# A change to a kernel

A Trainium2 kernel in Tile. Each change is traced through the code before it is run; then its result is given, and at the end why.

## The inputs

From the reference program:

~~~python
D_MODEL = 1024
BATCH = 1
SEQ = 512
DEPTH = 2
GRID_W = 64
CTX_LEN = 256
D_CONV = 512
CONV_K = 31
D_SSD = 512
SSD_HEADDIM = 64
SSD_HEADS = D_SSD // SSD_HEADDIM
SSD_GROUPS = 2
SSD_STATE = 128
SSD_CONV_K = 5
SSD_CHUNK = 128
D_BC = SSD_GROUPS * SSD_STATE
D_XBC = D_SSD + 2 * D_BC
D_MIX = D_CONV + D_SSD
D_IN = 2 * D_CONV + D_SSD + D_XBC + 2 * SSD_HEADS
MOE_GROUPS = 4
MOE_PER_GROUP = 4
N_EXPERTS = MOE_GROUPS * MOE_PER_GROUP
MOE_TOPK = 2
EXPERT_FF = 256
RMS_EPS = 1e-6
LN_EPS = 1e-5
kernel_name = "hymba_conformer_ssd_hmoe_prefix_dit"
_drawn_inputs = setup_inputs
def setup_inputs(seed: int = 0) -> dict:
    key = jax.random.key(seed)
    ks = iter(jax.random.split(key, 40))
    f32 = jnp.float32
    def nrm(shape, scale):
        return scale * jax.random.normal(next(ks), shape, f32)
    def gain(shape):
        return 1.0 + nrm(shape, 0.02)
    dt0 = jnp.exp(jax.random.uniform(next(ks), (DEPTH, 2, SSD_HEADS), f32,
                                     math.log(1e-3), math.log(1e-1)))
    return {
        "x": nrm((BATCH, SEQ, D_MODEL), 1.0),
        "c": nrm((BATCH, D_MODEL), 1.0),
        "ctx": nrm((BATCH, CTX_LEN, D_MODEL), 1.0),
        "c_ctx": nrm((D_MODEL,), 1.0),
        "w_ada": nrm((DEPTH, D_MODEL, 6 * D_MODEL), 0.5 * D_MODEL ** -0.5),
        "b_ada": nrm((DEPTH, 6 * D_MODEL), 0.02),
        "g_mix": gain((DEPTH, D_MODEL)),
        "g_ffn": gain((DEPTH, D_MODEL)),
        "w_in": nrm((DEPTH, D_MODEL, D_IN), D_MODEL ** -0.5),
        "conv_w": nrm((DEPTH, CONV_K, D_CONV), CONV_K ** -0.5),
        "conv_b": nrm((DEPTH, D_CONV), 0.02),
        "conv_ln_g": gain((DEPTH, D_CONV)),
        "conv_ln_b": nrm((DEPTH, D_CONV), 0.02),
        "ssd_conv_w": nrm((DEPTH, SSD_CONV_K, D_XBC), SSD_CONV_K ** -0.5),
        "ssd_conv_b": nrm((DEPTH, D_XBC), 0.02),
        "dt_bias": dt0 + jnp.log(-jnp.expm1(-dt0)),
        "a_log": jnp.log(jax.random.uniform(next(ks), (DEPTH, 2, SSD_HEADS), f32, 1.0, 16.0)),
        "d_skip": gain((DEPTH, SSD_HEADS)),
        "ssd_norm_g": gain((DEPTH, D_SSD)),
        "w_out": nrm((DEPTH, D_MIX, D_MODEL), D_MIX ** -0.5),
        "w_router_group": nrm((DEPTH, D_MODEL, MOE_GROUPS), D_MODEL ** -0.5),
        "b_router_group": nrm((DEPTH, MOE_GROUPS), 0.01),
        "w_router_expert": nrm((DEPTH, D_MODEL, N_EXPERTS), D_MODEL ** -0.5),
        "b_router_expert": nrm((DEPTH, N_EXPERTS), 0.01),
        "w_gate": nrm((DEPTH, N_EXPERTS, D_MODEL, EXPERT_FF), D_MODEL ** -0.5),
        "w_up": nrm((DEPTH, N_EXPERTS, D_MODEL, EXPERT_FF), D_MODEL ** -0.5),
        "w_down": nrm((DEPTH, N_EXPERTS, EXPERT_FF, D_MODEL), EXPERT_FF ** -0.5),
        "g_final": gain((D_MODEL,)),
    }
def setup_inputs(seed=0):
    import zlib
    import numpy as np
    out = dict(_drawn_inputs(seed))
    spreads = {}
    factors = {'ctx': 3.786,
     'c_ctx': 3.158,
     'g_mix': 3.989,
     'g_ffn': 3.431,
     'conv_b': 4.487,
     'conv_ln_g': 7.657,
     'conv_ln_b': 6.524,
     'ssd_conv_b': 4.738,
     'd_skip': 64.0,
     'ssd_norm_g': 6.37,
     'b_router_group': 8.0,
     'b_router_expert': 8.0,
     'g_final': 9.855}
    for name, (base, spread) in spreads.items():
        noise = np.random.default_rng([zlib.crc32(name.encode()), seed]).standard_normal(out[name].shape)
        drawn = base * np.exp(spread * noise) if base else spread * noise
        out[name] = jnp.asarray(drawn.astype(out[name].dtype))
    for name, factor in factors.items():
        out[name] = (out[name] * factor).astype(out[name].dtype)
    return out
~~~

## The kernel

This version passes the check below. Parts that the changes do not touch are left out, as marked.

~~~python
from contextlib import ExitStack, contextmanager
import concourse.bass as bass
import concourse.tile as tile
from concourse import mybir
from concourse.bass import ds
from concourse._compat import with_exitstack
F32 = mybir.dt.float32
F32R = mybir.dt.float32r
BF = mybir.dt.bfloat16
I32 = mybir.dt.int32
AF = mybir.ActivationFunctionType
OP = mybir.AluOpType
AX = mybir.AxisListType
PSUM = bass.MemoryType.PSUM
DRAM = bass.MemoryType.DRAM
P = 128
D = 1024
NL, NX = 512, 256
NT = NL + NX
K8 = 8
NE = 16
# ... lines 22 to 24 left out
NS = 3
CAPS = (([128] * NS, [208, 176, 160, 160, 144, 128, 112, 96, 96, 80, 80, 64, 48]),
        ([96] * NS, [160, 128, 112, 112, 96, 80, 80, 72, 72, 48, 48, 40, 40]))
ON_POOL = (2,)
MAXOV = (12, 11)
def bcast(src, offset, ap):
    return bass.AP(tensor=src.tensor, offset=src.offset + offset, ap=ap)
# ... lines 32 to 48 stand in the diff
                  w_in, conv_w, conv_b, conv_ln_g, conv_ln_b, ssd_conv_w, ssd_conv_b, dt_bias, a_log,
                  d_skip, ssd_norm_g, w_out, w_rg, b_rg, w_re, b_re, w_gate, w_up, w_down, g_final,
                  out, dbg=None, stop=None):
    nc = tc.nc
    dbg = dbg or (lambda *a: None)
    V, G, S, T = nc.vector, nc.gpsimd, nc.scalar, nc.tensor
    const = ctx.enter_context(tc.tile_pool(name="const", bufs=1))
    main = ctx.enter_context(tc.tile_pool(name="main", bufs=1))
    sml = ctx.enter_context(tc.tile_pool(name="sml", bufs=2))
    psum = ctx.enter_context(tc.tile_pool(name="psum", bufs=2, space=PSUM))
    dram = ctx.enter_context(tc.tile_pool(name="dram", bufs=1, space=DRAM))
    @contextmanager
    def behind(*inss):
        with ExitStack() as st:
            for ins in inss:
                st.enter_context(tc.issue_after(ins.ins))
            yield
    def mm_tile():
        return psum.tile([P, 1024], F32, name="mm")
    def tp_tile():
        return psum.tile([P, 512], F32, name="tp")
    def sm_tile():
        return psum.tile([P, 512], F32, name="sm")
    def chunk(src, i):
        return src[i * P:(i + 1) * P, :].rearrange("p (s f) -> p s f", s=2)
    def halves(t):
        return t.rearrange("p (s f) -> p s f", s=2)
    def load_x():
        t = main.tile([P, 2, 6, 512], F32, name="bigA")
        for src, c0, c1 in ((x, 0, 4), (ctxt, 4, 6)):
# ... lines 79 to 87 left out
    X = load_x()
    ones = const.tile([P, P], F32, name="ones")
# ... lines 90 to 92 left out
    def tri(name, pat, cm, op, dt=F32):
        t = const.tile([P, P], dt, name=name)
        G.affine_select(out=t, in_=ones, pattern=[[pat, P]], compare_op=op, fill=0.0, base=0,
                        channel_multiplier=cm)
# ... lines 97 to 110 left out
    G.affine_select(out=sel8, in_=ones[:, 0:8].rearrange("p (j s) -> p j s", s=2),
                    pattern=[[-32, 4], [-1, 2]], compare_op=OP.is_equal, fill=0.0, base=0,
                    channel_multiplier=1)
    selsum = const.tile([P, 20], F32, name="selsum")
    tmp4 = startp.tile([P, 4, 20], F32, name="tmp4")
    G.affine_select(out=tmp4, in_=ones[:, 0:80].rearrange("p (j s) -> p j s", s=20),
                    pattern=[[-32, 4], [-1, 20]], compare_op=OP.is_equal, fill=0.0, base=0,
                    channel_multiplier=1)
    V.tensor_reduce(selsum, tmp4.rearrange("p j s -> p s j"), axis=AX.X, op=OP.add)
    iota128 = const.tile([P, P], F32, name="iota128")
    G.iota(iota128, pattern=[[1, P]], base=0, channel_multiplier=0, allow_small_or_imprecise_dtypes=True)
    tokid = const.tile([P, 2, 6], F32, name="tokid")
    G.iota(tokid[:, 0], pattern=[[0, 6]], base=0, channel_multiplier=1, allow_small_or_imprecise_dtypes=True)
    G.iota(tokid[:, 1], pattern=[[1, 6]], base=0, channel_multiplier=0, allow_small_or_imprecise_dtypes=True)
    zrow = const.tile([P, 8], F32, name="zrow")
    V.memset(zrow, 0.0)
    w4 = const.tile([P, 4], F32, name="w4")
    for j in range(4):
        G.memset(w4[:, j:j + 1], float(8 >> j))
    exp0 = const.tile([P, 1], F32, name="exp0")
    S.activation(exp0, zrow[:, 0:1], AF.Exp)
    lg = const.tile([P, 6, 20], F32, name="lg")
    mhalf = const.tile([P, 8], F32, name="mhalf")
    V.memset(mhalf, -0.5)
    def columns(rows, n, name, pool=const):
        ps = sm_tile()
        T.transpose(ps[:, :n], rows, ident[:n, :n])
# ... lines 138 to 143 left out
    cstat = const.tile([P, K8, 16, 2], F32, name="cstat")
    V.tensor_copy(cstat, csil.rearrange("p (s k) -> p k s", s=2)[:, :, None, :].to_broadcast([P, K8, 16, 2]))
    start_stack.close()
    dtb = const.tile([P, 2, 16], F32, name="dtb")
    alog = const.tile([P, 2, 16], F32, name="alog")
    dsk = const.tile([P, 2, 8], F32, name="dsk")
    rb = const.tile([P, 2, 2, 20], F32, name="rb")
    wr = const.tile([P, 2, K8, 32], F32, name="wr")
# ... lines 152 to 164 stand in the diff
            nc.sync.dma_start(out=prow[off:off + n, :], in_=src.rearrange("l (k p) -> (l k) p", p=P))
        nc.sync.dma_start(out=prow[40:120, :], in_=ssd_conv_w.rearrange("l t (k p) -> (l t k) p", p=P))
        cwrow = main.tile([124, 2, P], F32, name="t4", bufs=8)
        nc.sync.dma_start(out=cwrow, in_=conv_w.rearrange("l t (k p) -> (t k) l p", p=P))
        nc.sync.dma_start(out=dtb.rearrange("p l e -> p (l e)"), in_=bcast(dt_bias, 0, [[0, P], [1, 32]]))
        nc.sync.dma_start(out=alog.rearrange("p l e -> p (l e)"), in_=bcast(a_log, 0, [[0, P], [1, 32]]))
# ... lines 171 to 179 left out
        for rows, dst in ((prow, pcol), (cwrow[:, 0], cwcol[0]), (cwrow[:, 1], cwcol[1])):
            n = dst.shape[1]
            ps = sm_tile()
            T.transpose(ps[:, :n], rows, ident[:n, :n])
# ... lines 184 to 188 left out
    def ada_steps(l, t):
        bt = main.tile([P, 512], F32, name="ad", bufs=3)
# ... lines 191 to 193 left out
            gm = main.tile([P, 512], F32, name="ad", bufs=3)
# ... lines 195 to 201 left out
            w = main.tile([P, 2048], F32, name="wraw", bufs=3)
# ... lines 203 to 227 left out
        if t > 0:
            ad = dram.tile([P, 512], F32, name=f"ada{l}{t}")
# ... lines 230 to 243 left out
    def row_bcast(l, *which, tile=None):
        r = main.tile([P, 2, 2, 512], F32, name="wraw", bufs=3) if tile is None else tile
        for i, (t, jj, s) in enumerate(which):
            nc.sync.dma_start(out=r[:, i], in_=bcast(adad[l, t], (64 * jj + s) * 512,
                                                     [[0, P], [32 * 512, 2], [1, 512]]))
        return [r[:, i] for i in range(len(which))]
# ... lines 250 to 256 left out
    def sumsq(src, ss, i):
        junk = main.tile([P, D], F32, name="t4", bufs=8)
        S.activation(halves(junk), src, AF.Square, accum_out=ss[:, i:i + 1])
    def big(q, dt=F32R):
        ts = (main.tile([P, K8, NL], dt, name=f"HL{q}"), main.tile([P, K8, NX], dt, name=f"HC{q}"))
        return lambda k, a, b: ts[0][:, k, a:b] if a < NL else ts[1][:, k, a - NL:b - NL]
    def modulate(src, n, hi, lo, scale, bias, mode):
        t = main.tile([P, 512], F32, name="ad", bufs=3)
# ... lines 265 to 269 left out
        (G if mode == 2 else V).tensor_sub(lo, t[:, :n], hi)
    def xcol(X, i, k):
        return X[:, k // 4, i, (k % 4) * P:(k % 4 + 1) * P]
    def norm_in(X, begin):
        ss = sml.tile([P, 8], F32, name="ss")
        for c0, c1, t0, t1, s in streams:
            for i in range(c0, c1):
                sumsq(X[:, :, i, :], ss, i)
            r = rstd_of(ss[:, c0:c1], c1 - c0, D, RMS_EPS)
            for i in range(c0, c1):
                V.tensor_scalar(X[:, :, i, :], X[:, :, i, :], r[:, i - c0:i - c0 + 1], None, op0=OP.mult)
        st = ExitStack()
        raw = st.enter_context(tc.tile_pool(name="rawp", bufs=1)).tile([P, K8, NT], F32, name="raw")
        for c0, c1, t0, t1, s in streams:
            for k in range(K8):
                ps = tp_tile()
                for i in range(c0, c1):
                    T.transpose(ps[:, (i - c0) * P:(i - c0 + 1) * P], xcol(X, i, k), ident)
                (S.copy if k % 2 else V.tensor_copy)(raw[:, k, t0:t1], ps[:, :t1 - t0])
        for _ in ada_steps(0, 0):
            pass
        begin()
        params()
        hh, hl = big(0), big(1)
        for k in range(K8):
            for d0, d1, s in ((0, NL, 0), (NL, NT, 1)):
                modulate(raw[:, k, d0:d1], d1 - d0, hh(k, d0, d1), hl(k, d0, d1),
# ... lines 297 to 306 stand in the diff
            d = main.tile([P, P], F32, name="diag", bufs=2)
            V.tensor_scalar(d, ident, r[:, 0:1], None, op0=OP.mult)
            dg.append(d)
        d0, d1, s = i0 * P, (i0 + 2) * P, i0 // 4
        for k in range(0, K8, 2):
            if i0 == 0:
                if k % 4 == 0:
                    pm = mm_tile()
                ps = pm[:, k % 4 * 256:k % 4 * 256 + 512]
            else:
                ps = (sm_tile if i0 == 2 and k >= 4 else tp_tile)()
            for j in range(4):
                T.matmul(ps[:, j * P:(j + 1) * P], xcol(X, i0 + j % 2, k + j // 2), dg[j % 2], start=True, stop=True)
            t = main.tile([P, 512], F32, name="ad", bufs=3)
            V.tensor_scalar(t[:, 0:256], ps[:, 0:256], gain1(1, k, s), shift1(1, k, s), op0=OP.mult, op1=OP.add)
            S.activation(t[:, 256:512], ps[:, 256:512], AF.Identity, scale=gain1(1, k + 1, s), bias=shift1(1, k + 1, s))
            t, ks = t.rearrange("p (k t) -> p k t", k=2), slice(k, k + 2)
            S.copy(h[0](ks, d0, d1), t)
            (G if s else V).tensor_sub(h[1](ks, d0, d1), t, h[0](ks, d0, d1))
    def load_w(src, c0, n, extra=None):
        kper = 8 if n == P else 4
        w = n + (0 if extra is None else 16)
        ts = []
        for k0 in range(0, K8, kper):
            t = main.tile([P, kper, w], F32, name="wp", bufs=2)
            r = src[k0 * P:(k0 + kper) * P]
            nc.sync.dma_start(out=t[:, :, :n], in_=r[:, c0:c0 + n].rearrange("(k p) n -> p k n", p=P))
            if extra is not None:
# ... lines 335 to 342 left out
            hi = main.tile([P, kper, t.shape[2]], F32R, name="t4", bufs=8)
            lo = main.tile([P, kper, t.shape[2]], F32R, name="t4", bufs=8)
# ... lines 345 to 348 left out
    def weights(reqs, eng, first=()):
        raw = [load_w(*reqs[0])]
        nxt = None
        for i in range(len(reqs)):
            cur = nxt if nxt is not None else split_w(raw.pop(0), (*first, eng)[0])
            nxt = None
            if i + 1 < len(reqs):
                raw.append(load_w(*reqs[i + 1]))
                nxt = split_w(raw.pop(0), (*first[i + 1:], eng)[0])
            yield cur
    def mm3(dst, k, lh, ll, rh, rl):
        T.matmul(dst, lh, rh, start=(k == 0), stop=False)
        T.matmul(dst, lh, rl, start=False, stop=False)
        T.matmul(dst, ll, rh, start=False, stop=(k == K8 - 1))
    cts = (4, 5, 0, 1, 2, 3, 6, 7)
    def in_weights(l):
# ... lines 365 to 371 left out
        return weights(reqs, G, (V, V, V, V) if l else ())
    slotc = const.tile([P, 2, 6], I32, name="slotc")
    for l in range(2):
        last = l == 1
        stream = nxt_stream if last else in_weights(0)
        first = []
        if l == 0:
            hh, hl = norm_in(X, lambda: first.append(next(stream)))
            queue.extend(ada_steps(*lt) for lt in ((0, 1), (0, 2), (1, 0)))
# ... lines 381 to 388 stand in the diff
        mixp = mix_stack.enter_context(tc.tile_pool(name=f"mix{l}", bufs=1, reuse_waits="tile"))
        def vtile():
            t = mixp.tile([P, 4, NT], F32, name="v")
            return [t[:, i] for i in range(4)]
        vt = vtile()
        for n, b in (("Y", 3), ("t2", 2)):
# ... lines 395 to 399 left out
        def proj_T(wh, wl, full):
            ps = mm_tile()
            for k in range(K8):
                for t0, t1 in ((0, NL), (NL, NT))[:2 if full else 1]:
                    mm3(ps[:, t0:t1], k, wh(k, 0, P), wl(k, 0, P),
                        hh(k, t0, t1), hl(k, t0, t1))
            return ps
        ng = NL if last else NT
        for i in range(4):
            wh, wl = first.pop() if first else next(stream)
            ps = proj_T(wh, wl, not last)
            S.activation(vt[i][:, :ng], ps[:, :ng], AF.Sigmoid)
            ada_fill(1)
            wh, wl = next(stream)
# ... lines 414 to 420 stand in the diff
        def z_chunk(half, i, wh, wl):
            n = 272 if half == 0 else 256
            only_dt = last and i >= 4
            if only_dt and half == 1:
                return
            a = 256 if only_dt else 0
            ps = mm_tile() if half else tp_tile()
            for k in range(K8):
                mm3(ps[:, a:n], k, hh(k, i * P, (i + 1) * P), hl(k, i * P, (i + 1) * P),
                    wh(k, a, n), wl(k, a, n))
            if half:
                V.tensor_copy(zs[:, i, 256:512], ps[:, 0:256])
            elif not only_dt:
                S.activation(zs[:, i, 0:256], ps[:, 0:256], AF.Silu)
            if half == 0:
# ... lines 436 to 443 left out
        spt = main.tile([P, 512], F32, name="ad", bufs=3)
        u, den, s2, hn = [spt[:, 96 * j:96 * j + 96] for j in range(4)]
        V.tensor_scalar(den, f96(dtr), -1.0, None, op0=OP.mult)
        V.tensor_tensor(den, den, f96(dtr), op=OP.min)
        S.activation(u, den, AF.Exp)
        V.tensor_scalar(den, u, 2.0, None, op0=OP.add)
# ... lines 450 to 457 left out
        V.scalar_tensor_tensor(f96(dts), f96(dtr), 0.0, hn, op0=OP.max, op1=OP.add)
        V.tensor_mul(dA, dts, av[:, l].rearrange("p (d h) -> p d h", d=2)[:, :, None, :].to_broadcast([P, 2, 6, 8]))
        cumd = dram.tile([96, P], F32, name=f"cumd{l}")
        def decays():
# ... lines 462 to 469 left out
            pt = tp_tile()
            T.transpose(pt[0:96, 0:P], f96(ncum), ident)
            cumT = main.tile([P, 512], F32, name="ad", bufs=3)
# ... lines 473 to 480 left out
        def xbc_tile(ct):
# ... lines 482 to 484 left out
            xpt = main.tile([P, 776], F32, name="t4", bufs=8)
# ... lines 486 to 492 left out
            xa = main.tile([P, 772], F32, name="t4", bufs=8)
# ... lines 494 to 502 left out
            for t0, t1, a0 in segs:
# ... lines 504 to 510 left out
                if ct < 4:
                    pt = tp_tile()
# ... lines 513 to 515 left out
                    c0 = t0 // P
# ... lines 517 to 537 left out
        def fill(n):
# ... lines 539 to 627 left out
        sng = main.tile([P, 512], F32, name="ad", bufs=3)
        nc.sync.dma_start(out=sng, in_=bcast(ssd_norm_g, l * 512, [[0, P], [1, 512]]))
        Sb, Sa, Sc = [main.tile([P, 4, 512], F32, name="wraw", bufs=3) for _ in range(3)]
# ... lines 631 to 634 left out
        for c in (4, 5, 0, 3, 1, 2):
            xw = main.tile([P, 2, 512], F32, name="t4", bufs=8)
            G.tensor_mul(v4(xw), hview(xs[:, c, :])[:, None].to_broadcast([P, 2, NH, 64]), both(ex[:, 1], c, 64))
            pt = tp_tile()
# ... lines 639 to 652 left out
        for i in range(1, 5):
            for d in range(2):
                c0, c1 = chain[d][i - 1], chain[d][i]
# ... lines 656 to 662 left out
        prev = ({5: 4, 0: 5, 1: 0, 2: 1, 3: 2}, {4: 5, 3: 4, 2: 3, 1: 2, 0: 1})
        def prep(c):
            for d in range(2):
# ... lines 666 to 668 left out
                G.affine_select(out=e, in_=e, pattern=[[0, NH], [(1, -1)[d], P]],
                                compare_op=OP.is_ge, fill=-1e30, base=0, channel_multiplier=(-1, 1)[d])
# ... lines 671 to 695 left out
        def inside(c, Y):
# ... lines 697 to 704 left out
            py = tp_tile()
# ... lines 706 to 713 left out
        def turn_y(c, Y):
            pt = tp_tile()
# ... lines 716 to 718 left out
            ks = slice(4, 8)
            S.copy(mh(ks, c * P, (c + 1) * P), p3)
            V.tensor_sub(ml(ks, c * P, (c + 1) * P), p3, mh(ks, c * P, (c + 1) * P))
        for _ in ln:
            pass
        mh, ml = big(0), big(1)
        act_streams = streams[:1 if last else 2]
        def out_weights(n4):
            raw, hi, lo = [], [], []
            if n4 == 2:
                t2 = main.tile([P, 2, 4, 256], F32R, name="wraw", bufs=3)
            for h in range(2):
                raw.append(main.tile([P, 4, 256], F32, name="wp", bufs=2))
                nc.sync.dma_start(out=raw[h], in_=w_out[l][512 * h:512 * h + 512, 256 * n4:256 * n4 + 256]
                                  .rearrange("(k p) n -> p k n", p=P))
            for h in range(2):
# ... lines 735 to 738 left out
                else:
                    hi.append(main.tile([P, 4, 256], F32R, name="t4", bufs=8))
                    lo.append(main.tile([P, 4, 256], F32R, name="t4", bufs=8))
# ... lines 742 to 755 left out
            t = main.tile([P, 2, 256], F32, name="ad", bufs=3)
# ... lines 757 to 760 left out
        X1 = xz
# ... lines 762 to 774 left out
        ws, units, Ys = {}, [], {}
# ... lines 776 to 796 left out
        nchk = 4 if last else 6
# ... lines 798 to 800 left out
        hTs = [main.tile([P, 4, 256], F32, name="t4", bufs=8) for _ in range(2)]
        class Pair:
# ... lines 803 to 805 left out
                    x = [main.tile([P, D], F32, name="wp", bufs=2) for _ in range(2)]
# ... lines 807 to 811 left out
            def scale(self, n):
                h, f0, f1 = ((0, 0, 512), (1, 0, 256), (1, 256, 512))[n]
                for j, x in enumerate(self.x):
                    xc = X1[:, h, self.i0 + j, f0:f1]
                    V.tensor_mul(x[h][:, f0:f1], xc, self.gr[:, h, f0:f1])
                    junk = main.tile([P, 512], F32, name="ad", bufs=3)
# ... lines 818 to 828 left out
            def logits(self, n):
                if n == 0:
                    self.pg = sm_tile()
                hT = hTs[min(n, 1)]
                for k in ((0, 2), (4,), (6,))[n]:
                    pt = tp_tile()
# ... lines 835 to 839 left out
                    for j in (k % 4, k % 4 + 1):
                        T.matmul(self.pg[32 * j:32 * j + 32, 0:256], wr[:, l, k // 4 * 4 + j, :], hT[:, j, :],
                                 start=(k < 4), stop=(k >= 4))
            def finish(self):
                lT = main.tile([P, 512], F32, name="ad", bufs=3)
                self.last_copy = S.copy(lT[:, 0:256], self.pg[:, 0:256])
                pt = tp_tile()
                for j in range(2):
                    T.matmul(pt[:, j * 20:(j + 1) * 20], lT[:, j * P:(j + 1) * P], selsum, start=True, stop=True)
                for j in range(2):
                    V.scalar_tensor_tensor(lg[:, self.i0 + j, :], pt[:, j * 20:(j + 1) * 20], self.r[:, j:j + 1],
                                           rb[:, l, self.i0 // 4, :], op0=OP.mult, op1=OP.add)
        pr = None
        for i0 in order[::2]:
            out_proj(2, ws[2], i0)
            if pr is not None:
# ... lines 856 to 858 left out
            pr = Pair(i0)
            pr.scale(0)
            pr.logits(0)
            out_proj(3, ws[3], i0)
            pr.scale(1)
            pr.logits(1)
            pr.scale(2)
            pr.norm()
        mix_stack.close()
# ... lines 868 to 875 stand in the diff
        nc.sync.dma_start(out=ysl[nrow:nrow + 1, :].rearrange("o (p k) -> (o p) k", p=P), in_=zrow)
        def part(m, q):
            if m % 2 == 0 or q == 0:
                j = q if m % 2 == 0 else 0
                if m % 2 == 0:
                    t, td = main.tile([P, 4096], F32R, name=f"HL{q}"), main.tile([P, 2048], F32R, name=f"HC{q}")
                    gu = [t[:, 0:2048], t[:, 2048:4096]]
                else:
                    gu = [main.tile([P, 2048], F32R, name="wraw", bufs=3) for _ in range(2)]
                    td = main.tile([P, 2048], F32R, name="wraw", bufs=3)
# ... lines 886 to 893 stand in the diff
            n = src.shape[1] // 2
            nc.sync.dma_start(out=t.rearrange("p (k f) -> p k f", k=n), in_=src[:, n * (j % 2):n * (j % 2) + n, :])
            return t
        raw, parts, gu, dn = {}, {}, {}, {}
        raw[0] = [load_piece(0, j) for j in range(6)]
        before = moep.tile([P, 16, 16], F32, name="before")
        G.affine_select(out=before, in_=ones[:, 0:1, None].to_broadcast([P, 16, 16]), pattern=[[1, 16], [-1, 16]],
                        compare_op=OP.is_gt, fill=0.0, base=0, channel_multiplier=0)
        if last:
            grow = row_bcast(l, (2, 1, 0), tile=X1[:, :, 4:5, :].rearrange("p h c f -> p c h f"))
            nc.sync.dma_start(out=X1[:, :, 5, :], in_=bcast(g_final, 0, [[0, P], [512, 2], [1, 512]]))
# ... lines 905 to 907 left out
        def rt(name, *shape, dt=F32):
            return moep.tile([P, *shape], dt, name=name)
        C = nchk
# ... lines 911 to 914 left out
        def largest(out, vals):
            V.tensor_reduce(out, vals, axis=AX.X, op=OP.max)
# ... lines 917 to 930 left out
        V.scalar_tensor_tensor(keyg, ge, 0.0, w4c, op0=OP.is_ge, op1=OP.mult)
        V.scalar_tensor_tensor(key1, el, 0.0, w4e, op0=OP.is_ge, op1=OP.mult)
        largest(m1, key1)
        largest(mg, keyg)
        V.tensor_tensor(oh1, key1, bce(m1), op=OP.is_equal)
        V.tensor_tensor(ohg, keyg, bc4(mg), op=OP.is_equal)
# ... lines 937 to 939 left out
        V.scalar_tensor_tensor(key2, key2, 0.0, w4e, op0=OP.is_ge, op1=OP.mult)
        largest(m2, key2)
        V.tensor_tensor(oh2, key2, bce(m2), op=OP.is_equal)
# ... lines 943 to 957 left out
        V.tensor_reduce(den, egx, axis=AX.X, op=OP.add)
        S.activation(ev.rearrange("p c g -> p (c g)"), v2, AF.Exp)
        V.tensor_mul(ev, ev, ohg)
        V.tensor_reduce(vs, ev, axis=AX.X, op=OP.add)
# ... lines 962 to 986 left out
        idx0, cw0 = rt("idx0", NS, dt=I32), rt("cw0", NS)
        for e in range(NS):
            RK = main.tile([P, C, P], BF, name="t4", bufs=8)
            V.tensor_tensor(RK, iota128[:, None, :].to_broadcast([P, C, P]),
                            R[:, :, e:e + 1].to_broadcast([P, C, P]), op=OP.is_equal)
            pt = sm_tile()
            for c in range(2 * C):
                T.matmul(pt[:, 0:5], RK[:, c % C, :], TW[:, c, e, :], start=(c == 0), stop=(c == 2 * C - 1))
            routed = token_weight(pt, 1, idx0[:, e:e + 1], cw0[:, e:e + 1])
        def split_load(i, engs, nxt, pieces=range(6)):
            if pieces[0] == 0:
                parts[i] = [part(i, q) for q in range(2)]
                gu[i], dn[i] = [p[0] for p in parts[i]], [p[1] for p in parts[i]]
                raw[i + 1] = []
            for j in pieces:
                r, eng = raw[i][j], engs[j]
                hi, lo = [p[0][j // 2][:, j % 2 * D:(j % 2 + 1) * D] if j < 4 else p[1][j % 2] for p in parts[i]]
                S.copy(hi, r)
                eng.tensor_sub(lo, r, hi)
                if nxt is not None:
                    raw[i + 1].append(load_piece(nxt, j))
        gathered = []
        def gather(icol, n=P):
            xg = main.tile([P, D], F32, name="t4", bufs=8)
            gathered.append(G.indirect_dma_start(out=xg[:n], out_offset=None, in_=h2d,
                                                 in_offset=bass.IndirectOffsetOnAxis(ap=icol[:n], axis=0)))
            return xg
        def turned(xg, n=P):
            xg3 = xg.rearrange("t (p k) -> t k p", k=K8)
            for h in range(2):
                pt = tp_tile()
                for k in range(4):
                    T.transpose(pt[:, k * P:k * P + n], xg3[:n, 4 * h + k, :], ident[:n, :n])
                yield slice(4 * h, 4 * h + 4), pt.rearrange("p (k t) -> p k t", k=4)[:, :, :n]
        def turn(xg, n):
            xh, xl = [main.tile([P, K8, P], F32R, name="t4", bufs=8)[:, :, :n] for _ in range(2)]
            for ks, pt in turned(xg, n):
                S.copy(xh[:, ks, :], pt)
                V.tensor_sub(xl[:, ks, :], pt, xh[:, ks, :])
            return xh, xl
        def swiglu(ph, wcol, n=P):
            hid = main.tile([P, 512], F32, name="ad", bufs=3)[:n, 0:256]
            S.activation(hid, ph[:n, 0:256], AF.Silu)
            V.scalar_tensor_tensor(hid, hid, wcol[:n], ph[:n, 256:512], op0=OP.mult, op1=OP.mult)
            return hid
        def up(w, xT, ph, q, n):
            xh, xl = xT
            for k in range(K8):
                fs = slice(k * 256, (k + 1) * 256)
                mm3(ph[:n, q * 256:(q + 1) * 256], k, xh[:, k, :], xl[:, k, :], w[0][q][:, fs], w[1][q][:, fs])
        def turned_hid(hid, n=P):
            pt = sm_tile()
            h3 = hid.rearrange("t (p k) -> t k p", k=2)
            for k in range(2):
                T.transpose(pt[:, k * P:k * P + n], h3[:, k, :], ident[:n, :n])
            return pt[:, 0:256].rearrange("p (k t) -> p k t", k=2)[:, :, :n]
        def turn_hid(hid, n):
            pt = turned_hid(hid, n)
            hT = main.tile([P, 2, 2, P], F32R, name="ad", bufs=3)[:, :, :, :n]
# ... lines 1046 to 1058 stand in the diff
                    V.tensor_mul(y[:n, h * 512:(h + 1) * 512], py[:n, h * 512:(h + 1) * 512], grow[0][:n, h, :])
            else:
                V.tensor_copy(y[:n, 0:512], py[:n, 0:512])
                S.copy(y[:n, 512:1024], py[:n, 512:1024])
            nc.scalar.dma_start(out=ysl[sum(size[:b]):sum(size[:b + 1]), :], in_=y[:n])
        def expert(i):
            p, static = items[i][:2]
            return p if static else nc.sync.value_load(eidi[0:1, p:p + 1], min_val=NS, max_val=NE - 1)
        def slots():
            n = NE - NS
            sqPO = main.tile([P, 2, 16, 16], F32, name="ad", bufs=3)
            sq, PO = sqPO[:, 0], sqPO[:, 1]
            pos, tmp = rt("pos", 16), rt("tmp", 16)
            V.tensor_copy(pos[:, :NS], iota128[:, n:16])
            V.scalar_tensor_tensor(sq[:, :n, :n], before[:, :n, :n], 0.5, cnt[:, None, NS:].to_broadcast([P, n, n]),
                                   op0=OP.mult, op1=OP.add)
            V.tensor_tensor(sq[:, :n, :n], sq[:, :n, :n], cnt[:, NS:, None].to_broadcast([P, n, n]), op=OP.is_gt)
            V.tensor_reduce(pos[:, NS:], sq[:, :n, :n], axis=AX.X, op=OP.add)
            V.tensor_tensor(PO, pos[:, :, None].to_broadcast([P, 16, 16]), iota128[:, None, :16].to_broadcast([P, 16, 16]),
                            op=OP.is_equal)
            eid = moep.tile([1, 16], F32, name="eid")
            V.tensor_mul(sq[0:1], PO[0:1].rearrange("o e p -> o p e"), iota128[0:1, None, :16].to_broadcast([1, 16, 16]))
            V.tensor_reduce(eid, sq[0:1], axis=AX.X, op=OP.add)
            eidi = moep.tile([1, 16], I32, name="eidi")
            V.tensor_copy(eidi, eid)
            B1, cap, sh = rt("B1", 16), rt("cap", 16), rt("sh", 16)
            for dst, src in ((B1, block0), (cap, capv), (sh, rowsh)):
# ... lines 1086 to 1107 left out
            slot, row = rt("slot", 2, C), rt("row", 2, C)
# ... lines 1109 to 1118 left out
        def slot_tokens():
            RK = [main.tile([P, C, P], BF, name="t4", bufs=8) for q in range(2)]
# ... lines 1121 to 1123 left out
            BO = main.tile([P, 2 * C, nblk], BF, name="ad", bufs=3)
            V.tensor_tensor(BO, iota128[:, None, :nblk].to_broadcast([P, 2 * C, nblk]),
                            bf.rearrange("p q c -> p (q c)")[:, :, None].to_broadcast([P, 2 * C, nblk]), op=OP.is_equal)
            BV = main.tile([P, 2 * C, nblk, 5], BF, name="t4", bufs=8)
            V.tensor_mul(BV, BO[:, :, :, None].to_broadcast([P, 2 * C, nblk, 5]),
                         tv[:, :, None, :].to_broadcast([P, 2 * C, nblk, 5]))
            pt = mm_tile()
            for i in range(2 * C):
                T.matmul(pt[:, :nblk * 5], RK[i // C][:, i % C, :], BV[:, i].rearrange("p b v -> p (b v)"),
                         start=(i == 0), stop=(i == 2 * C - 1))
            idx, cw = rt("idx", nblk, dt=I32), rt("cw", nblk)
            token_weight(pt, nblk, idx, cw)
            V.tensor_sub(SL, SL, sh[:, None, :].to_broadcast([P, C, 16]))
            V.tensor_mul(OH, OH, SL[:, None].to_broadcast([P, 2, C, 16]))
            V.tensor_reduce(row, OH, axis=AX.X, op=OP.add)
            V.tensor_scalar(slotc[:, :, :C], row, float(nrow), None, op0=OP.min)
            eb = moep.tile([1, M_x + 1], F32, name="eb")
            ebc = moep.tile([1, M_x, 16], F32, name="ebc")
            V.tensor_tensor(ebc, ninc[0:1, None, :].to_broadcast([1, M_x, 16]),
                            iota128[0:1, :M_x, None].to_broadcast([1, M_x, 16]), op=OP.is_le)
            V.tensor_reduce(eb[:, :M_x], ebc, axis=AX.X, op=OP.add)
            V.tensor_scalar(eb[:, :M_x], eb[:, :M_x], float(NE - 1), None, op0=OP.min)
            V.tensor_copy(eb[:, M_x:], ninc[0:1, 15:16])
            ebi = moep.tile([1, M_x + 1], I32, name="ebi")
            V.tensor_copy(ebi, eb)
            idxd = dram.tile([M_x, P], I32, name=f"idxd{l}")
            cwd = dram.tile([M_x, P], F32, name=f"cwd{l}")
            ebd = dram.tile([M_x, 1], I32, name=f"ebd{l}")
            nc.scalar.dma_start(out=idxd.rearrange("b p -> p b"), in_=idx[:, NB:])
# ... lines 1153 to 1159 stand in the diff
        with behind(pr.last_copy):
            split_load(0, (G,) * 3, expert(1), range(3))
# ... lines 1162 to 1256 stand in the diff
        V.scalar_tensor_tensor(halves(o), X[:, :, i, :], r[:, 0:1], X[:, :, 5, :], op0=OP.mult, op1=OP.mult)
        nc.sync.dma_start(out=out[0, i * P:(i + 1) * P, :], in_=o)
    moe_stack.close()
_INS = ["x", "c", "ctx", "c_ctx", "w_ada", "b_ada", "g_mix", "g_ffn", "w_in", "conv_w", "conv_b",
        "conv_ln_g", "conv_ln_b", "ssd_conv_w", "ssd_conv_b", "dt_bias", "a_log", "d_skip", "ssd_norm_g",
        "w_out", "w_router_group", "b_router_group", "w_router_expert", "b_router_expert",
        "w_gate", "w_up", "w_down", "g_final"]
_OUTS = [((1, 512, 1024), "float32")]
def kernel(**inputs):
# ... lines 1266 to 1272 left out
    for name in _INS:
        a = _np.ascontiguousarray(inputs[name])
        arrays[f"in_{name}_dram"] = a
        args.append(nc.dram_tensor(f"in_{name}_dram", a.shape, _mybir.dt.from_np(a.dtype), kind="ExternalInput").ap())
    for i, (shape, dtype) in enumerate(_OUTS):
        dt = _mybir.dt.from_np(_np.dtype(dtype))
        args.append(nc.dram_tensor(f"out_{i}_dram", shape, dt, kind="ExternalOutput").ap())
# ... lines 1280 to 1284 left out
~~~

## The check

Each version is built for the chip and then run in the instruction-level simulator with its race detector on. The run must end, and the outputs must be finite and agree with the reference within bounds. A version can fail by a data race, a semaphore race, a deadlock, NaN or inf, wrong values, a read of memory that it has not written, or a refusal by the build. The simulator fills memory that was never written with NaN and refuses most reads of bytes that still belong to an earlier tile. Tile gives a tile its slot at its first write; tiles of one tag take their slots in the order in which the code first writes them, while other ready work may be reordered; a deadlock over slots is found when the kernel is built.

## Change 1, to the kernel above

~~~diff
--- before.py
+++ after.py
@@ -32,17 +32,21 @@
 def places(caps):
     static, dyn = caps
     nd = sum(n > P for n in dyn)
-    seq, single = [(e, True, n) for e, n in enumerate(static)], list(range(nd, len(dyn)))
+    seq, single = [(e, True, n) for e, n in enumerate(static)], list(range(nd, len(dyn) - 2))
     for p in range(nd):
         seq.append((p, False, dyn[p]))
         k = -(-len(single) // (nd - p))
         seq += [(q, False, dyn[q]) for q in single[:k]]
         single = single[k:]
+    seq += [(p, False, dyn[p]) for p in (len(dyn) - 2, len(dyn) - 1)]
     out, b, row = [], 0, 0
     for p, static, n in seq:
-        out.append((p, static, b, row, n))
+        out.append((p, static, b, 0, row, n))
         b += -(-n // P)
         row += n
+    (p, _, b, _, row, n), (p1, *_, n1) = out[-2:]
+    assert n <= P // 2 and n1 <= P // 2
+    out[-2:] = (p, False, b, 0, None, n), (p1, False, b, P // 2, None, n1)
     return out
 @with_exitstack
 def hybrid_kernel(ctx: ExitStack, tc: tile.TileContext, x, c, ctxt, c_ctx, w_ada, b_ada, g_mix, g_ffn,
@@ -152,13 +156,17 @@
     pcol = const.tile([P, 120], F32, name="pcol")
     cwcol = [const.tile([P, 124], F32, name=f"cwcol{l}") for l in range(2)]
     av = const.tile([P, 2, 16], F32, name="av")
+    half = const.tile([P, 2], F32, name="half")
+    for j in range(2):
+        G.affine_select(out=half[:, j:j + 1], in_=ones[:, 0:1], pattern=[[0, 1]], compare_op=OP.is_ge, fill=0.0,
+                        base=(P // 2 - 1, -P // 2)[j], channel_multiplier=(-1, 1)[j])
     block0, capv, rowsh = [const.tile([P, 2, 16], F32, name=n) for n in ("block0", "capv", "rowsh")]
     for l in range(2):
-        for p, static, b, row, n in places(CAPS[l]):
+        for p, static, b, s0, row, n in places(CAPS[l]):
             j = p + NE - NS if static else p
-            G.memset(block0[:, l, j:j + 1], 128.0 * b)
+            G.memset(block0[:, l, j:j + 1], float(P * b + s0))
             G.memset(capv[:, l, j:j + 1], float(n))
-            G.memset(rowsh[:, l, j:j + 1], float(P * b - row))
+            G.memset(rowsh[:, l, j:j + 1], float(P * b + s0 - row) if row is not None else -1e5)
     def params():
         prow = main.tile([120, P], F32, name="t4", bufs=8)
         for off, n, src in ((0, 8, conv_b), (8, 8, conv_ln_g), (16, 8, conv_ln_b), (24, 16, ssd_conv_b)):
@@ -297,10 +305,10 @@
                          gain1(0, k, s), shift1(0, k, s), 2 if s else 0)
         st.close()
         return hh, hl
-    def norm_pair(h, i0, combine):
+    def norm_pair(h, i0, ready):
         dg = []
         for i in (i0, i0 + 1):
-            junk = combine(i)
+            junk = ready(i)
             ss = sml.tile([P, 8], F32, name="ss")
             S.activation(halves(junk), X[:, :, i, :], AF.Square, accum_out=ss[:, 0:1])
             r = rstd_of(ss, 1, D, RMS_EPS)
@@ -381,8 +389,18 @@
         else:
             first.append(nxt_first)
             hh, hl = h1 = big(0), big(1)
-            for i0 in (0, 2):
-                norm_pair(h1, i0, combine)
+            def ready(i):
+                if i < 4:
+                    pick_kept(i)
+                    nc.sync.dma_start(out=chunk(xsave, i), in_=X[:, :, i, :])
+                    return bufs[i][0]
+                return main.tile([P, D], F32, name="t4", bufs=8)
+            norm_pair(h1, 0, ready)
+            norm_pair(h1, 2, ready)
+            for i in (4, 5):
+                fetch(i)
+                combine(i)
+                pick_kept(i)
             moe_stack.close()
             queue.extend(ada_steps(*lt) for lt in ((1, 1), (1, 2)))
         mix_stack = ExitStack()
@@ -414,7 +432,7 @@
             ps = proj_T(wh, wl, not last)
             V.tensor_mul(vt[i][:, :ng], ps[:, :ng], vt[i][:, :ng])
             if last and i == 2:
-                norm_pair(h1, 4, combine)
+                norm_pair(h1, 4, ready)
             ada_fill(2)
         xz = main.tile([P, 2, 6, 512], F32, name="bigA")
         xs, zs = xz[:, 0], xz[:, 1]
@@ -868,8 +886,10 @@
         moe_stack = ExitStack()
         moep = moe_stack.enter_context(tc.tile_pool(name=f"moe{l}", bufs=1, reuse_waits="tile"))
         items, M_x = places(CAPS[l]), MAXOV[l]
-        size = [min(P, n - j) for *_, n in items for j in range(0, n, P)]
-        NB, nrow = len(size), sum(size)
+        size = [min(P, n - j) for *_, n in items[:-2] for j in range(0, n, P)]
+        nrow = sum(size)
+        size.append(P)
+        NB = len(size)
         nblk = NB + M_x
         nst = NB * P
         ysl = dram.tile([nrow + 1, D], F32, name=f"ysl{l}")
@@ -886,8 +906,8 @@
                 return gu, [td[:, 0:1024], td[:, 1024:2048]]
             t = moep.tile([P, 4096], F32R, name="C01")
             return [t[:, 0:2048], t[:, 2048:4096]], [main.tile([P, D], F32R, name="wp", bufs=2) for _ in range(2)]
-        def load_piece(e, j):
-            t = moep.tile([P, D], F32, name=f"raw{j}")
+        def load_piece(e, j, place=None):
+            t = moep.tile([P, D], F32, name=f"raw{j if place is None else place}")
             w = (w_gate, w_up, w_down)[j // 2]
             src = w[l][e] if isinstance(e, int) else w[l][ds(e, 1)].rearrange("a r f -> (a r) f")
             src = src.rearrange("(p k) f -> p k f", p=P)
@@ -1046,13 +1066,18 @@
             S.copy(hT[:, 0], pt)
             V.tensor_sub(hT[:, 1], pt, hT[:, 0])
             return hT
-        def down(w, hT, b):
-            py, n = mm_tile(), size[b]
+        def down(w, hT, b, part=None):
+            n = size[b]
+            py = mm_tile() if part != 1 else kept[0]
             for k in range(2):
                 for x_, j in ((0, 0), (0, 1), (1, 0)):
                     for h in range(2):
                         T.matmul(py[:n, h * 512:(h + 1) * 512], hT[:, x_, k, :], w[j][k][:, h * 512:(h + 1) * 512],
-                                 start=(k == 0 and x_ == 0 and j == 0), stop=(k == 1 and x_ == 1))
+                                 start=(k == 0 and x_ == 0 and j == 0 and part != 1),
+                                 stop=(k == 1 and x_ == 1 and part != 0))
+            if part is not None:
+                kept.append(py)
+                return
             y = main.tile([P, D], F32, name="t4", bufs=8)
             if last:
                 for h in range(2):
@@ -1153,7 +1178,7 @@
             nc.scalar.dma_start(out=cwd.rearrange("b p -> p b"), in_=cw[:, NB:])
             nc.scalar.dma_start(out=ebd.rearrange("b o -> o b"), in_=ebi[:, :M_x])
             return idx, cw, ebi, idxd, cwd, ebd
-        blocks = [(i, items[i][2] + j, j == 0) for i in range(NE) for j in range(-(-items[i][4] // P))]
+        units = [(i, items[i][2] + j, j == 0) for i in range(NE) for j in range(-(-items[i][5] // P))]
         col = lambda b: gather(idx0[:, b:b + 1] if b < NS else idx[:, b:b + 1], size[b])
         xgs = {0: col(0), 1: col(1)}
         pos, cap, sh, ninc, SL, row, eidi, bf, rf = slots()
@@ -1162,95 +1187,128 @@
         with behind(pr.last_copy, gathered[1], routed):
             split_load(0, (G,) * 6, expert(1), range(3, 6))
         xT = turn(xgs.pop(0), size[0])
-        hid, prev_i = None, None
-        for i, b, new in blocks:
+        hid, prev, kept = None, None, []
+        def overflow():
+            nrun = nc.values_load(ebi[0:1, M_x:M_x + 1], min_val=0, max_val=M_x)
+            with tc.For_i(0, nrun) as i:
+                ic = moep.tile([P, 1], I32, name="icl")
+                nc.sync.dma_start(out=ic, in_=idxd[ds(i, 1)].rearrange("a p -> p a"))
+                wc = moep.tile([P, 1], F32, name="wcl")
+                nc.sync.dma_start(out=wc, in_=cwd[ds(i, 1)].rearrange("a p -> p a"))
+                ec = moep.tile([1, 1], I32, name="ecl")
+                nc.sync.dma_start(out=ec, in_=ebd[ds(i, 1)])
+                e = nc.sync.value_load(ec[0:1, 0:1], min_val=0, max_val=NE - 1)
+                w6 = [load_piece(e, j) for j in range(4)]
+                xT = main.tile([P, K8, P], F32, name="t4", bufs=8)
+                for ks, pt in turned(gather(ic[:, 0:1])):
+                    V.tensor_copy(xT[:, ks, :], pt)
+                ph = sm_tile()
+                for q in range(2):
+                    for k in range(K8):
+                        T.matmul(ph[:, q * 256:(q + 1) * 256], xT[:, k, :], w6[2 * q + k // 4][:, k % 4 * 256:(k % 4 + 1) * 256],
+                                 start=(k == 0), stop=(k == K8 - 1))
+                w6 += [load_piece(e, j, j - 4) for j in (4, 5)]
+                hT = main.tile([P, 512], F32, name="ad", bufs=3)
+                V.tensor_copy(hT[:, 0:256].rearrange("p (k t) -> p k t", k=2), turned_hid(swiglu(ph, wc[:, 0:1])))
+                py = mm_tile()
+                for h in range(2):
+                    for k in range(2):
+                        T.matmul(py[:, h * 512:(h + 1) * 512], hT[:, k * P:(k + 1) * P], w6[4 + k][:, h * 512:(h + 1) * 512],
+                                 start=(k == 0), stop=(k == 1))
+                y = main.tile([P, D], F32, name="t4", bufs=8)
+                V.tensor_copy(y, py)
+                icf = moep.tile([P, 1], F32, name="icf")
+                V.tensor_copy(icf, ic)
+                for c0, c1, t0, t1, s in act_streams:
+                    for j in range(c0, c1):
+                        pick = moep.tile([P, P], F32, name="pick")
+                        V.tensor_scalar(pick, iota128, icf[:, 0:1], float(-j * P), op0=OP.subtract, op1=OP.is_equal)
+                        py = mm_tile()
+                        for h in range(2):
+                            T.matmul(py[:, h * 512:(h + 1) * 512], pick, y[:, h * 512:(h + 1) * 512], start=True, stop=True)
+                        t = main.tile([P, D], F32, name="t4", bufs=8)
+                        V.tensor_mul(halves(t), halves(py), grow[s])
+                        V.tensor_add(X1[:, :, j, :], X1[:, :, j, :], halves(t))
+        bufs = {}
+        def fetch(i):
+            if 2 * i < (6 if last else 4):
+                ts = [moep.tile([P, D], F32, name=f"raw{2 * i + q}") for q in range(2)]
+            elif i < 4:
+                ts = [main.tile([P, D], F32, name="t4", bufs=8) for q in range(2)]
+            else:
+                ts = [moep.tile([P, D], F32, name=f"raw{2 * (i - 4) + q}") for q in range(2)]
+            for q, t in enumerate(ts):
+                G.indirect_dma_start(out=t, out_offset=None, in_=ysl,
+                                     in_offset=bass.IndirectOffsetOnAxis(ap=slotc[:, q, i:i + 1], axis=0))
+            bufs[i] = ts
+        def combine(i):
+            ya, yb = bufs[i]
+            (G if i % 2 else V).tensor_add(ya, ya, yb)
+            if not last:
+                V.tensor_mul(halves(ya), halves(ya), grow[i // 4])
+            V.tensor_add(X1[:, :, i, :], X1[:, :, i, :], halves(ya))
+        def pick_kept(i):
+            py = mm_tile()
+            for h in range(2):
+                T.matmul(py[:, h * 512:(h + 1) * 512], pick[:, i, :], yk[i // 4][:, h * 512:(h + 1) * 512], start=True, stop=True)
+            V.tensor_add(X1[:, :, i, :], X1[:, :, i, :], halves(py))
+        for n, (i, b, new) in enumerate(units):
+            second = i == NE - 1
             if b + 2 == NS:
                 idx, cw, ebi, idxd, cwd, ebd = slot_tokens()
             if b + 2 < NB:
                 xgs[b + 2] = col(b + 2)
+            if n == len(units) - 2:
+                cwk = rt("cwk", 2)
+                V.tensor_mul(cwk, cw[:, b:b + 1].to_broadcast([P, 2]), half)
             ph = sm_tile()
             up(gu[i], xT, ph, 0, size[b])
-            hT = turn_hid(hid, size[b - 1]) if b else None
+            hT = turn_hid(hid, size[prev[1]]) if n else None
             nxT = turn(xgs.pop(b + 1), size[b + 1]) if b + 1 < NB else None
             up(gu[i], xT, ph, 1, size[b])
-            xT = nxT
-            hid = swiglu(ph, (cw0 if b < NS else cw)[:, b:b + 1], size[b])
-            if b:
-                down(dn[prev_i], hT, b - 1)
-            if new:
-                if i + 1 < NE:
-                    with behind(*([routed] if i == 0 else [])):
-                        split_load(i + 1, (V, V, G, G, V, V) if i else (G, G, G, G, V, V), expert(i + 2) if i + 2 < NE else None)
-            prev_i = i
-        down(dn[prev_i], turn_hid(hid, size[-1]), NB - 1)
-        nrun = nc.values_load(ebi[0:1, M_x:M_x + 1], min_val=0, max_val=M_x)
-        if not last:
-            grow = row_bcast(l, *[(2, 1, st[4]) for st in act_streams])
-        with tc.For_i(0, nrun) as i:
-            ic = moep.tile([P, 1], I32, name="icl")
-            nc.sync.dma_start(out=ic, in_=idxd[ds(i, 1)].rearrange("a p -> p a"))
-            wc = moep.tile([P, 1], F32, name="wcl")
-            nc.sync.dma_start(out=wc, in_=cwd[ds(i, 1)].rearrange("a p -> p a"))
-            ec = moep.tile([1, 1], I32, name="ecl")
-            nc.sync.dma_start(out=ec, in_=ebd[ds(i, 1)])
-            e = nc.sync.value_load(ec[0:1, 0:1], min_val=0, max_val=NE - 1)
-            w6 = [load_piece(e, j) for j in range(6)]
-            xT = main.tile([P, K8, P], F32, name="t4", bufs=8)
-            for ks, pt in turned(gather(ic[:, 0:1])):
-                V.tensor_copy(xT[:, ks, :], pt)
-            ph = sm_tile()
-            for q in range(2):
-                for k in range(K8):
-                    T.matmul(ph[:, q * 256:(q + 1) * 256], xT[:, k, :], w6[2 * q + k // 4][:, k % 4 * 256:(k % 4 + 1) * 256],
-                             start=(k == 0), stop=(k == K8 - 1))
-            hT = main.tile([P, 512], F32, name="ad", bufs=3)
-            V.tensor_copy(hT[:, 0:256].rearrange("p (k t) -> p k t", k=2), turned_hid(swiglu(ph, wc[:, 0:1])))
-            py = mm_tile()
+            if b + 1 < NB:
+                xT = nxT
+                wcol = (cw0 if b < NS else cw)[:, b:b + 1]
+            else:
+                wcol = cwk[:, int(second):int(second) + 1]
+            hid = swiglu(ph, wcol, size[b])
+            if n:
+                down(dn[prev[0]], hT, prev[1], 0 if second else None)
+            if new and i + 1 < NE:
+                with behind(*([routed] if i == 0 else [])):
+                    split_load(i + 1, (V, V, G, G, V, V) if i else (G, G, G, G, V, V), expert(i + 2) if i + 2 < NE else None)
+            prev = (i, b)
+            if i == NE - 2:
+                if not last:
+                    grow = []
+                    for st in act_streams:
+                        t = moep.tile([P, D], F32, name=f"raw{4 + st[4]}")
+                        grow += row_bcast(l, (2, 1, st[4]), tile=t.rearrange("p (o h f) -> p o h f", o=1, h=2))
+                overflow()
+                for c in range(4):
+                    fetch(c)
+                pick = main.tile([P, nchk, P], F32, name="t4", bufs=8)
+                idf = rt("idf", 1)
+                V.tensor_copy(idf, idx[:, NB - 1:NB])
+                for c in range(nchk):
+                    V.tensor_scalar(pick[:, c], iota128, idf[:, 0:1], float(-c * P), op0=OP.subtract, op1=OP.is_equal)
+        down(dn[NE - 1], turn_hid(hid, P), NB - 1, 1)
+        for c in range(4):
+            combine(c)
+        yk = []
+        for st in act_streams:
+            t = main.tile([P, D], F32, name="t4", bufs=8)
             for h in range(2):
-                for k in range(2):
-                    T.matmul(py[:, h * 512:(h + 1) * 512], hT[:, k * P:(k + 1) * P], w6[4 + k][:, h * 512:(h + 1) * 512],
-                             start=(k == 0), stop=(k == 1))
-            y = main.tile([P, D], F32, name="t4", bufs=8)
-            V.tensor_copy(y, py)
-            icf = moep.tile([P, 1], F32, name="icf")
-            V.tensor_copy(icf, ic)
-            for c0, c1, t0, t1, s in act_streams:
-                for j in range(c0, c1):
-                    pick = moep.tile([P, P], F32, name="pick")
-                    V.tensor_scalar(pick, iota128, icf[:, 0:1], float(-j * P), op0=OP.subtract, op1=OP.is_equal)
-                    py = mm_tile()
-                    for h in range(2):
-                        T.matmul(py[:, h * 512:(h + 1) * 512], pick, y[:, h * 512:(h + 1) * 512], start=True, stop=True)
-                    t = main.tile([P, D], F32, name="t4", bufs=8)
-                    V.tensor_mul(halves(t), halves(py), grow[s])
-                    V.tensor_add(X1[:, :, j, :], X1[:, :, j, :], halves(t))
-        bufs = []
+                V.tensor_mul(t[:, h * 512:(h + 1) * 512], kept[0][:, h * 512:(h + 1) * 512], grow[st[4]][:, h, :])
+            yk.append(t)
         if not last:
             nxt_stream = in_weights(1)
             nxt_first = next(nxt_stream)
             xsave = dram.tile([NL, D], F32, name="xsave")
-        def combine(i, last=last):
-            if i == 0:
-                bufs.extend(moep.tile([P, D], F32, name=f"raw{j}") for j in range(4))
-            elif i in (2, 3):
-                t = main.tile([P, 2048], F32, name="wraw", bufs=3)
-                bufs.extend(t[:, j * D:(j + 1) * D] for j in range(2))
-            elif i >= 4:
-                bufs.extend(main.tile([P, D], F32, name="t4", bufs=8) for j in range(2))
-            ya, yb = bufs.pop(0), bufs.pop(0)
-            for q, t in enumerate((ya, yb)):
-                G.indirect_dma_start(out=t, out_offset=None, in_=ysl,
-                                     in_offset=bass.IndirectOffsetOnAxis(ap=slotc[:, q, i:i + 1], axis=0))
-            (G if i % 2 else V).tensor_add(ya, ya, yb)
-            if not last:
-                V.tensor_mul(halves(ya), halves(ya), grow[i // 4])
-            V.tensor_add(X1[:, :, i, :], X1[:, :, i, :], halves(ya))
-            if not last and i < 4:
-                nc.sync.dma_start(out=chunk(xsave, i), in_=X1[:, :, i, :])
-            return ya
         X = X1
     for i in range(4):
-        o = combine(i)
+        pick_kept(i)
+        o = bufs[i][0]
         ss = sml.tile([P, 8], F32, name="ss")
         S.activation(halves(o), X[:, :, i, :], AF.Square, accum_out=ss[:, 0:1])
         r = rstd_of(ss, 1, D, RMS_EPS)
~~~

### Trace

1. Hunks.
- `places`: items become 6-tuples (p, static, block, row offset s0, ysl row, n). The last two dynamic places share a block at partitions 0 and 64.
- Constants: `half` [P,2], with `block0` and `rowsh` using s0.
- `norm_pair` takes `ready`.
- Layer 1 start: `ready`, `fetch`, `combine` and `pick_kept`.
- Sizes: `size`, `nrow`, `NB`.
- `load_piece` takes a place, so it picks a raw tag.
- `down` takes `part`: an mm PSUM tile is kept.
- Main loop: `units`, `cwk`, `overflow()` moved, `fetch`/`pick` early (t4, raw tags), `yk` (t4).
- Tail: `combine` rewritten without `last=last`; `pick_kept(i)` added to the output loop.

2. `places`, layer 0: nd = 5 (208, 176, 160, 160, 144), single = 5..10. The loop takes 2, 1, 1, 1, 1, and places 11 and 12 (64, 48) come last. 3 + 13 = 16 = NE. Layer 1: nd = 1, single = 1..10, all taken at once, then 40 and 40. The assertion n ≤ 64 holds in both. Both last items carry the block of `out[-2]`. `size` gets one P for them, so NB is that block + 1, and nrow excludes it. `units` reads `items[i][5]`, the new place of n. The counts agree.

3. Do tokens of the shared block read a bad ysl row? `rowsh` is -1e5, so row = slot + 1e5, and `V.tensor_scalar(slotc[:, :, :C], row, float(nrow), None, op0=OP.min)` sends them to row nrow, which is filled from `zrow`. For overflow slots at or above NB·128, the largest other shift leaves at least 2·128 + row, still at or past nrow. Closed, as far as printed: the slot formula itself is left out.

4. `half`: column 0 keeps 63 - p ≥ 0, column 1 keeps p - 64 ≥ 0. `cwk` is written at n = len(units) - 2, before its first read as `wcol` in that same trip (b = NB - 1, so the else arm is taken). The second expert uses column 1. `xT` survives, because it is replaced only when `b + 1 < NB`. Each expert's hid is zero in the other's rows.

5. PSUM accumulation. In the last trip `down(dn[14], hT, NB-1, 0)` takes an mm tile, two banks, one per h. The first matmul in each bank has start; part 1 has none and adds. The zero region of a start matmul is one 2 KiB bank (the Trainium skill, the PSUM page), and nothing else opens a group in these banks in between: `overflow()` was traced at the end of trip 14, before the kept tile. With mm bufs=2 the other slot stays free, and `turn_hid` uses sm. `yk` reads kept on VectorE, with one PSUM input. Closed.

6. Raw tags. `split_load(15, ..., None)` consumes raw[15] and loads nothing further, so raw0..5 become free. Layer 0's `grow` takes raw4 and raw5; the overflow loop uses raw0..3, then raw0 and raw1 for pieces 4 and 5 after the up matmuls. `fetch(0)` and `fetch(1)` take raw0..3, while 2 and 3 take four t4. The ysl rows they read were written by `down` through item 13, traced in trip 14 before the fetches. The shared block writes no ysl row. In order.

7. Is t4 (8 slots) a deadlock? At the last trip: xh, xl, four fetched, pick = 7. After `combine` the two yb go and `yk` adds two, leaving ya2, ya3, pick, yk0 and yk1: 5. `next(nxt_stream)` splits two requests, 4 tiles, so the fourth must wait for a release. ya2 is released by the Square of `norm_pair(h1, 2, ready)`, whose `ready` for i < 4 takes no t4 tile. Its work does not depend on the waiting split and may be scheduled ahead. `proj_T`, which needs that weight, comes later. No cycle shows; the lines of `split_w` and `in_weights` are partly left out.

8. `fetch(4)` and `fetch(5)` run in layer 1 before `moe_stack.close()`, reusing raw0..3 once ya0 and ya1 are done after `norm_pair(h1, 0, ready)`. With i = 4 and 5 the first two branches of `fetch` are false whether the limit is 4 or 6. `grow` still holds raw4 and raw5. The memory is sound.

9. Which values do the closures see then? `combine` now reads:
`if not last:` / `V.tensor_mul(halves(ya), halves(ya), grow[i // 4])`.
The removed version was `def combine(i, last=last)`, which bound the layer's value at definition. The new one reads the variable of `hybrid_kernel` at call time. For i = 0..3 of layer 0, it is called inside the l = 0 trip, `last` is False, and the gate is applied. For i = 4 and 5 the calls are in the l = 1 trip, after `last = l == 1` has run, so `last` is True. The multiplication by `grow[1]` is skipped and the ungated sum goes into `X1[:, :, i, :]`.

10. Was the gate applied elsewhere for those rows? In `down`, `grow[0]` is multiplied only under `if last:`, and layer 0's `down` calls ran with `last` False: plain copies into ysl. So the gate for context tokens 0..255 is missing for every static and dynamic row that goes through ysl. Only the overflow and kept parts (`yk`, `grow[st[4]]`) have it.

11. Does it reach the output? The gate comes from `w_ada` at scale 0.5·D^-0.5 and `c_ctx` times 3.158, so its entries are of order one with either sign; leaving it out changes context rows at full size. `norm_pair(h1, 4, ready)` normalises X chunks 4 and 5, and layer 1's state chain `{5: 4, 0: 5, 1: 0, ...}` carries them into chunks 0..3. `d_skip` times 64 makes the scan's share smaller, but routing in layer 1 chooses top experts, so a small shift can flip tokens. Values stay finite.

12. The remaining places. Other late-bound names in layer 1's first lines (`grow`, `ysl`, `bufs`, `pick`, `yk`, `X`) still hold layer 0's objects, since they are rebound only later. In the output loop `pick_kept(i)` uses `yk[0]` and four picks; `nchk` is 4. `pick` inside `overflow` is local. The reused names `units` and `prev` are rebound before use in each layer.

13. Weighing: no hang or unwritten read shows; the t4 pressure in step 7 is the possible but unlikely fault. The late-bound `last` is certain on every schedule. The forecast is finite values that differ from the reference, with the remaining doubt being how far the context error reaches the 512 output tokens.

Verdict before the run: it gives wrong values (chance of passing: 5 in 100).

### Result

The version deadlocked.

~~~text
DeadlockException: Deadlock detected!
Tile wraw_7254 (needed by I-7255, InstDMACopy from kernel.py::211) is waiting for a slot of tag 'wraw' (without tag= or offset=, a tile's tag is its name) of pool 'main' (bufs=3); all of that tag's slots are held by wraw_6714, wraw_6715, wraw_6716.
Tile wp_7036 (needed by I-7037, InstDMACopy from kernel.py::341) is waiting for a slot of tag 'wp' (without tag= or offset=, a tile's tag is its name) of pool 'main' (bufs=2); all of that tag's slots are held by wp_6718, wp_6719.
Tile t4_6786 (needed by I-6750, BassTileLoopBlock from kernel.py::1193) is waiting for a slot of tag 't4' (without tag= or offset=, a tile's tag is its name) of pool 'main' (bufs=8); only 2 of that tag's slots are held (by t4_6540, t4_6541), but this control-flow block can't start until as many are free as its body uses.
If the tiles on a line above must be live at the same time, raise bufs= for their tag or give some of them another tag.
  line 1338, in kernel: with _tile.TileContext(nc, schedule_with_timeline_sim=True) as tc:
~~~

## Trying a fix

The third line names the block: the `tc.For_i` of `overflow()` needs tag `t4`, and `t4_6540` and `t4_6541` are held. They are likely xh and xl of the shared block: `xT` is read by `up` in trips 14 and 15, and the change put `overflow()` between them. Six slots stay free. Layer 0's body makes `xg`, `xT`, `y` and six `t`, nine tiles over eight slots; layer 1's makes seven. The old loop ran after the last `up`. The `wraw` and `wp` lines follow: part 15 holds those slots until the last `down`. The body must fit six; one `t` for all chunks makes four. Moving the loop would undo the overlap. Separately, steps 9 and 10 hold: `combine` must bind `last` when defined.

~~~diff
--- before.py
+++ after.py
@@ -1220,4 +1220,5 @@
                 icf = moep.tile([P, 1], F32, name="icf")
                 V.tensor_copy(icf, ic)
+                t = main.tile([P, D], F32, name="t4", bufs=8)
                 for c0, c1, t0, t1, s in act_streams:
                     for j in range(c0, c1):
@@ -1227,5 +1228,4 @@
                         for h in range(2):
                             T.matmul(py[:, h * 512:(h + 1) * 512], pick, y[:, h * 512:(h + 1) * 512], start=True, stop=True)
-                        t = main.tile([P, D], F32, name="t4", bufs=8)
                         V.tensor_mul(halves(t), halves(py), grow[s])
                         V.tensor_add(X1[:, :, j, :], X1[:, :, j, :], halves(t))
@@ -1242,5 +1242,5 @@
                                      in_offset=bass.IndirectOffsetOnAxis(ap=slotc[:, q, i:i + 1], axis=0))
             bufs[i] = ts
-        def combine(i):
+        def combine(i, last=last):
             ya, yb = bufs[i]
             (G if i % 2 else V).tensor_add(ya, ya, yb)
~~~

The body then takes four `t4` slots beside the two held ones, in both layers. Each write of `t` waits for the previous add, both on VectorE. Tag `ad` just fits: one live `hid` plus two in the body. The bound `last` gives chunks 4 and 5 their gate. The remaining risk is step 7: nine `t4` tiles around `next(nxt_stream)`, where `ya2` must be released first; its Square does not depend on the waiting split, so a pass is likelier. Chance of passing: 73 in 100.

The patched version passed the check.

The run confirms that the loop can start and that step 7's `t4` pressure after it blocks nothing in the build; the patched version was not run on a chip. The patch cures the fault: the loop keeps its place before trip 15, and the shared `t` orders only VectorE operations. It gives up separate chunk buffers. By the code, `t` could instead take `raw2` from `moep`, free after the up matmuls; no run tested that. No run tested the `combine` hunk alone, so it is not proven.

One sentence of the try needs a correction. Of part 15's three `wraw` tiles, the two in `gu` are last read by trip 15's `up`; only the third `wraw` tile and the two `wp` tiles are held until the last `down`. Both come after the loop, so the `wraw` and `wp` lines still follow from the third. The message does not say what `t4_6540` and `t4_6541` hold; that they are `xh` and `xl` of the shared block is read from the code.

## Why change 1 failed

By the message, a loop block starts only when as many slots of a tag are free as its body uses, so whatever stays live across the block lowers what it can get. Waiting does not help here: trip 15, which would release the held tiles, takes `ph = sm_tile()` after the loop's own `sm` tiles. Before the change, layer 0's body with the same nine `t4` tiles passed with `bufs=8`, because no expert still needed its `xT` there.

On a chip. The build stops while the instructions are being ordered, so no program exists and nothing reaches a chip.

The trace in hindsight. Step 7 went wrong. It asked about `t4` but counted only from the last trip onward, after the loop, and closed with "No cycle shows". It never asked what the loop needs on entry. Step 4 had the deciding fact, "`xT` survives, because it is replaced only when `b + 1 < NB`", and step 6 followed only the raw tags through `overflow()`. The removed lines showed that the loop once ran after the last `down`.

The ranking in step 13, with no hang, falls with it, although the pressure that step 7 did weigh, after the loop, proved harmless in the patched version. The late-bound `last` of steps 9 to 11 was not reached by the failing run. The code supports steps 9 and 10, and the patched version binds `last` at definition. How far the missing gate would move the output was not run.

To carry over. When a dynamic loop is moved, or a tile is kept live across one, list the tiles that only work after the loop can release, tag by tag, and set the slots left free against the slots of that tag that its body uses. A body may make more tiles than it uses slots, as the nine tiles over eight slots did before the change.
